# A change to a kernel

A Trainium2 kernel in Tile for eight cores. Each change is traced through the code before it is run; then its result is given, and at the end why.

## The inputs

From the reference program:

~~~python
D_MODEL = 2048
BATCH = 1
SEQ = 256
DEPTH = 1
HEAD_DIM = 64
N_NSA_HEADS = D_MODEL // (2 * HEAD_DIM)
N_NSA_KV = N_NSA_HEADS // 4
NSA_HPG = N_NSA_HEADS // N_NSA_KV
N_SB_HEADS = D_MODEL // (4 * HEAD_DIM)
N_FOX_HEADS = D_MODEL // (4 * HEAD_DIM)
MIX_WIDTH = (N_NSA_HEADS + N_SB_HEADS + N_FOX_HEADS) * HEAD_DIM
CMP_LEN = 32
CMP_STRIDE = 16
SLC_LEN = 64
SLC_TOPK = 8
WINDOW = 512
Q_BLOCK = 128
N_GROUPS = 4
EXPERTS_PER_GROUP = 4
N_EXPERTS = N_GROUPS * EXPERTS_PER_GROUP
INNER_TOPK = 2
D_FF_EXPERT = D_MODEL // 8
ALPHA = (2 * DEPTH) ** 0.25
BETA_INIT = (8 * DEPTH) ** -0.25
EPS = 1e-5
NEG_BIG = -1e30
SEL_BONUS = 1e6
NSA_Q_W = N_NSA_HEADS * HEAD_DIM
NSA_KV_W = N_NSA_KV * HEAD_DIM
SB_W = N_SB_HEADS * HEAD_DIM
FOX_W = N_FOX_HEADS * HEAD_DIM
PROJ_SIZES = (NSA_Q_W, NSA_KV_W, NSA_KV_W, NSA_KV_W, NSA_KV_W, NSA_KV_W, NSA_KV_W, 3 * N_NSA_HEADS, SB_W, SB_W, SB_W, FOX_W, FOX_W, FOX_W, N_FOX_HEADS)
V_PARTS = (2, 4, 6, 10, 13)
F32 = jnp.float32
~~~

The reference program's inputs, by name, type and shape, before any split over the cores:

~~~text
x: bfloat16 [1, 256, 2048]
w_in: bfloat16 [1, 2048, 5688]
cmp_pos_k: bfloat16 [1, 32, 64]
cmp_w1_k: bfloat16 [1, 32, 64, 64]
cmp_w2_k: bfloat16 [1, 64, 64]
cmp_pos_v: bfloat16 [1, 32, 64]
cmp_w1_v: bfloat16 [1, 32, 64, 64]
cmp_w2_v: bfloat16 [1, 64, 64]
fox_forget_bias: bfloat16 [1, 8]
norm_nsa: bfloat16 [1, 1024]
norm_sb: bfloat16 [1, 512]
norm_fox: bfloat16 [1, 512]
w_out: bfloat16 [1, 2048, 2048]
ln1_g: bfloat16 [1, 2048]
ln1_b: bfloat16 [1, 2048]
router_group_w: bfloat16 [1, 2048, 4]
router_group_b: bfloat16 [1, 4]
router_expert_w: bfloat16 [1, 2048, 16]
router_expert_b: bfloat16 [1, 16]
expert_w_gate: bfloat16 [1, 16, 2048, 256]
expert_w_up: bfloat16 [1, 16, 2048, 256]
expert_w_down: bfloat16 [1, 16, 256, 2048]
ln2_g: bfloat16 [1, 2048]
ln2_b: bfloat16 [1, 2048]
~~~

## The kernel

This version passes the check below.

~~~python
import contextlib
import numpy as np
import ml_dtypes
from concourse import mybir, bass
BF = mybir.dt.bfloat16
F32 = mybir.dt.float32
ACT = mybir.ActivationFunctionType
ALU = mybir.AluOpType
AX = mybir.AxisListType
GROUP = [list(range(8))]
ALPHA = 2.0 ** 0.25
EPS = 1e-5
NEG = -1e30
CORES = ("core_a", "core_b", "hbm")
C_NQ, C_CK, C_CV, C_SK, C_SV, C_WK, C_WV, C_NG = 0, 1024, 1280, 1536, 1792, 2048, 2304, 2560
C_SBQ, C_SBK, C_SBV, C_FQ, C_FK, C_FV, C_FF = 2608, 3120, 3632, 4144, 4656, 5168, 5680
def input_shard_spec():
    return {
        "w_out": (None, None, CORES),
        "fox_forget_bias": (None, CORES),
        "norm_sb": (None, CORES),
        "norm_fox": (None, CORES),
        "expert_w_gate": (None, CORES, None, None),
        "expert_w_up": (None, CORES, None, None),
        "expert_w_down": (None, None, None, CORES),
    }
def _consts():
    p = np.arange(128)
    ident = np.eye(128)
    causal = np.where(p[None, :] > p[:, None], NEG, 0.0)
    strict_t = np.where(p[:, None] >= p[None, :], NEG, 0.0)
    u = (p[:, None] <= p[None, :]).astype(np.float64)
    nl = -(p[:, None] >= p[None, :]).astype(np.float64)
    t = np.arange(256).reshape(2, 128).T
    n = np.arange(16)
    cmask = np.where(16 * n[None, None, :] + 31 > t[:, :, None], NEG, 0.0)
    valid = 0.5 * (t >= 31)
    ak = np.zeros((128, 256))
    ak[:3] = np.arange(256)[None, :]
    ae = np.zeros((128, 16))
    ae[:3] = (16 * n + 31)[None, :]
    ae[:3, 15] = 0
    iota1 = np.tile(np.arange(1, 129)[None, :], (128, 1))
    cb = np.concatenate([ident, causal, strict_t, u, nl, cmask.reshape(128, 32), iota1, valid], axis=1)
    aug = np.concatenate([ak[:3], ae[:3]], axis=1)
    sl = np.zeros((8, 3, 1024), dtype=np.float64)
    own = np.zeros((8, 34))
    for c in range(8):
        for h in range(4):
            s = float(np.float32(2.0 ** (-8.0 * (4 * (c // 2) + h + 1) / 16)))
            for i in range(3):
                hi = float(np.asarray(s).astype(ml_dtypes.bfloat16))
                sl[c, i, h * 256:(h + 1) * 256] = hi
                s -= hi
        for e in range(2):
            own[c, e * 16 + 2 * c + e] = 1.0
        own[c, 32] = 1 - c % 2
        own[c, 33] = c % 2
    e3 = np.eye(3)
    return cb.astype(ml_dtypes.bfloat16), aug.astype(ml_dtypes.bfloat16), e3.astype(np.float32), sl.astype(ml_dtypes.bfloat16), own.astype(np.float32)
def kernel(tc, ins, outs):
    nc = tc.nc
    cb_np, aug_np, e3_np, sl_np, own_np = _consts()
    aug_d = nc.inline_tensor(aug_np, name="aug")
    e3_d = nc.inline_tensor(e3_np, name="e3")
    cb_d = nc.inline_tensor(cb_np, name="cb")
    sl_d = nc.inline_tensor(sl_np, name="slopes")
    own_d = nc.inline_tensor(own_np, name="ownm")
    V, S, T, G = nc.vector, nc.scalar, nc.tensor, nc.gpsimd
    D = nc.sync
    w_in = ins["w_in"][0].rearrange("(k p) c -> p k c", p=128)
    x_d = ins["x"][0]
    S.preload_act_table_set("natural_log_exp_and_others")
    pid = nc.sync.partition_id()
    grp = pid // 2
    par = pid % 2
    with contextlib.ExitStack() as st:
        pool = st.enter_context(tc.sbuf_pool(name="sb", bufs=1))
        pp = st.enter_context(tc.psum_pool(name="ps", bufs=2))
        st.enter_context(tc.manual_schedule(engines={mybir.EngineType.PE, mybir.EngineType.DVE, mybir.EngineType.Activation, mybir.EngineType.Pool}))
        def sb(shape, dt, name, tag=None):
            return pool.tile(shape, dt, name=name, tag=tag or name)
        def ps(shape, dt, tag):
            return pp.tile(shape, dt, name=tag, tag=tag)
        xs = sb([128, 2, 2048], BF, "xs", "big0")
        cb = sb([128, cb_np.shape[1]], BF, "cb")
        x_v = x_d.rearrange("(t p) c -> p t c", p=128)
        D.dma_start(out=xs[:, :, 0:1024], in_=x_v[:, :, 0:1024])
        D.dma_start(out=cb[:], in_=cb_d[:, :])
        D.dma_start(out=xs[:, :, 1024:2048], in_=x_v[:, :, 1024:2048])
        ident = cb[:, 0:128]
        causal = cb[:, 128:256]
        strict_t = cb[:, 256:384]
        cmask = cb[:, 640:672]
        iota1 = cb[:, 672:800]
        ub = cb[:, 384:512]
        cf = sb([128, 384], F32, "cf")
        ones2 = sb([128, 256], F32, "ones2")
        onesb = sb([128, 128], BF, "onesb")
        zb = sb([128, 512], BF, "zb")
        V.memset(zb[:], 0.0)
        def warm(n, N=256):
            wt = ps([128, 512], F32, "pp")
            for _ in range(n):
                T.matmul(wt[:, 0:N], zb[:, 0:128], zb[:, 0:N], start=True, stop=True)
        warm(18)
        validf = sb([128, 2], F32, "validf")
        epst = sb([128, 1], F32, "epst")
        G.memset(ones2[:, 0:128], 1.0)
        G.memset(ones2[:, 128:256], -1.0)
        G.memset(onesb[:], 1.0)
        G.memset(epst[:], EPS)
        G.tensor_copy(cf[:, 0:128], ident)
        G.tensor_copy(cf[:, 128:384], cb[:, 384:640])
        G.tensor_copy(validf[:], cb[:, 800:802])
        identf, f_u, f_nl = cf[:, 0:128], cf[:, 128:256], cf[:, 256:384]
        f_one, f_none = ones2[:, 0:128], ones2[:, 128:256]
        def wdma(t_ap, cols, off):
            D.dma_start(out=t_ap, in_=w_in[:, :, bass.ds(off, cols)])
        w_q = sb([128, 16, 256], BF, "w_q", "wq")
        wdma(w_q[:], 256, C_NQ + grp * 256)
        w_k = sb([128, 16, 64], BF, "w_k")
        wdma(w_k[:], 64, C_SK + par * 512 + grp * 64)
        qT = sb([67, 4, 256], BF, "qT")
        kT = sb([67, 256], BF, "kT")
        kcT = sb([67, 16], BF, "kcT")
        qF = sb([67, 256], BF, "qF")
        kF = sb([67, 256], BF, "kF")
        e3 = sb([67, 3], F32, "e3")
        G.memset(qF[64:67, :], 1.0)
        D.dma_start(out=qT[64:67].rearrange("p h t -> p (h t)"), in_=sl_d[bass.ds(pid, 1), :, :].rearrange("a r c -> (a r) c"))
        D.dma_start(out=kT[64:67, :], in_=aug_d[:, 0:256])
        D.dma_start(out=kcT[64:67, :], in_=aug_d[:, 256:272])
        D.dma_start(out=e3[64:67, :], in_=e3_d[:, :])
        w_v1 = sb([128, 16, 80], BF, "w_v1")
        wdma(w_v1[:, :, 0:64], 64, C_SV + par * 512 + grp * 64)
        wdma(w_v1[:, :, 64:76], 12, C_NG + grp * 12)
        wdma(w_v1[:, :, 76:77], 1, C_FF + pid)
        fb = sb([128, 1], BF, "fb")
        D.dma_start(out=fb[:], in_=ins["fox_forget_bias"][0].partition_broadcast(128))
        own = sb([128, 34], F32, "own")
        D.dma_start(out=own[:], in_=own_d[bass.ds(pid, 1), :].rearrange("a c -> (a c)").partition_broadcast(128))
        def wload2(off0, off1, name, tag):
            t = sb([128, 16, 128], BF, name, tag)
            wdma(t[:, :, 0:64], 64, off0)
            wdma(t[:, :, 64:128], 64, off1)
            return t
        posr = sb([32, 2, 64], BF, "posr")
        for i, s in enumerate("kv"):
            D.dma_start(out=posr[:, i, :], in_=ins["cmp_pos_" + s][0])
        w_c = wload2(C_CK + grp * 64, C_CV + grp * 64, "w_c", "wt0")
        cw1 = sb([128, 2, 16, 64], BF, "cw1")
        cw2 = sb([64, 2, 64], BF, "cw2")
        for i, s in enumerate("kv"):
            for half in range(2):
                D.dma_start(out=cw1[half * 64:half * 64 + 64, i, :, :],
                            in_=ins["cmp_w1_" + s][0, half * 16:half * 16 + 16].rearrange("l d e -> d l e"))
            D.dma_start(out=cw2[:, i, :], in_=ins["cmp_w2_" + s][0])
        w_sb = wload2(C_SBQ + pid * 64, C_SBK + pid * 64, "w_sb", "wt1")
        w_f = wload2(C_FQ + pid * 64, C_FK + pid * 64, "w_f", "wt2")
        w_v2 = sb([128, 16, 128], BF, "w_v2", "wt3")
        wdma(w_v2[:, :, 0:64], 64, C_SBV + pid * 64)
        wdma(w_v2[:, :, 64:128], 64, C_FV + pid * 64)
        ngc = sb([128, 1], BF, "ngc")
        D.dma_start(out=ngc[0:64, :], in_=ins["norm_sb"][0].rearrange("(p o) -> p o", o=1))
        D.dma_start(out=ngc[64:128, :], in_=ins["norm_fox"][0].rearrange("(p o) -> p o", o=1))
        ngr = sb([8, 128], BF, "ngr")
        D.dma_start(out=ngr[:], in_=ins["norm_nsa"][0].rearrange("(k p) -> k p", p=128))
        w_o = sb([128, 2, 8, 256], BF, "w_o")
        wo_d = ins["w_out"][0]
        D.dma_start(out=w_o[:, 0], in_=wo_d[0:1024].rearrange("(r p) c -> p r c", p=128))
        D.dma_start(out=w_o[0:64, 1], in_=wo_d[1024:1536].rearrange("(r p) c -> p r c", p=64))
        xo = sb([128, 2, 256], BF, "xo")
        D.dma_start(out=xo[:], in_=x_v[:, :, bass.ds(pid * 256, 256)])
        D.dma_start(out=w_o[64:128, 1], in_=wo_d[1536:2048].rearrange("(r p) c -> p r c", p=64))
        def gate_dma(t_ap, src_ap):
            G.tensor_copy(t_ap, src_ap)
        xT = sb([128, 16, 256], BF, "xT", "big1")
        for kq in range(4):
            pt = ps([128, 4, 256], BF, "pt")
            for j in range(4):
                k = kq * 4 + j
                for tt in range(2):
                    T.transpose(pt[:, j, tt * 128:(tt + 1) * 128], xs[:, tt, k * 128:(k + 1) * 128], ident)
            if kq % 2 == 0:
                V.tensor_copy(xT[:, kq * 4:kq * 4 + 4, :], pt[:])
            else:
                S.copy(xT[:, kq * 4:kq * 4 + 4, :], pt[:])
        def projT(w, M=128, c0=0):
            acc = ps([128, 256], F32, "pp")
            for k in range(16):
                T.matmul(acc[0:M, :], w[:, k, c0:c0 + M], xT[:, k, :], start=(k == 0), stop=(k == 15))
            return acc
        def qk_pair(w, qd, kd):
            a = projT(w)
            V.tensor_scalar(qd, a[0:64, :], 0.125, None, op0=ALU.mult)
            S.copy(kd, a[64:128, :])
        def projN(w, c0, N):
            acc = ps([128, 2, 256], F32, "pp")
            for tt in range(2):
                for k in range(16):
                    T.matmul(acc[:, tt, 0:N], xT[:, k, tt * 128:(tt + 1) * 128], w[:, k, c0:c0 + N], start=(k == 0), stop=(k == 15))
            return acc
        for i in range(2):
            a = projT(w_q, 128, i * 128)
            V.tensor_scalar(qT[0:64, 2 * i], a[0:64], 0.125, None, op0=ALU.mult)
            S.mul(qT[0:64, 2 * i + 1], a[64:128], 0.125)
        a = projT(w_k, 64)
        S.copy(kT[0:64], a[0:64])
        nm = sb([128, 2, 4], F32, "nm")
        rs = sb([128, 2, 4], F32, "rs")
        PTs = []
        def scores(pr):
            sA = ps([128, 2, 256], F32, "sc")
            sB = ps([128, 2, 128], F32, "sc")
            for h in range(2):
                hh = 2 * pr + h
                T.matmul(sA[:, h, :], qT[:, hh, 128:256], kT[:, :], start=True, stop=False)
                T.matmul(sA[:, h, 128:256], ident, causal, start=False, stop=True)
            for h in range(2):
                hh = 2 * pr + h
                T.matmul(sB[:, h, :], qT[:, hh, 0:128], kT[:, 0:128], start=True, stop=False)
                T.matmul(sB[:, h, :], ident, causal, start=False, stop=True)
            P = sb([128, 6, 128], BF, f"P{pr}")
            V.reduce_max(nm[:, 1, 2 * pr:2 * pr + 2], sA[:], axis=AX.X, negate=True)
            V.reduce_max(nm[:, 0, 2 * pr:2 * pr + 2], sB[:], axis=AX.X, negate=True)
            for h in range(2):
                hh = 2 * pr + h
                S.activation(P[:, 2 + 2 * h:4 + 2 * h, :].rearrange("p a b -> p (a b)"), sA[:, h, :], ACT.Exp, bias=nm[:, 1, hh:hh + 1], accum_out=rs[:, 1, hh:hh + 1])
            for h in range(2):
                hh = 2 * pr + h
                S.activation(P[:, h, :], sB[:, h, :], ACT.Exp, bias=nm[:, 0, hh:hh + 1], accum_out=rs[:, 0, hh:hh + 1])
            return P
        def ptrans(pr, P):
            ptp = ps([128, 6, 128], BF, "pt")
            for i in range(6):
                T.transpose(ptp[:, i, :], P[:, i, :], ident)
            PT = sb([128, 6, 128], BF, f"PT{pr}")
            V.tensor_copy(PT[:, 0:3], ptp[:, 0:3])
            S.copy(PT[:, 3:6], ptp[:, 3:6])
            return PT
        def pv(PT):
            po = ps([128, 2, 2, 64], F32, "po")
            for h in range(2):
                T.matmul(po[:, 0, h, :], PT[:, h, :], v1[:, 0, :], start=True, stop=True)
            for h in range(2):
                T.matmul(po[:, 1, h, :], PT[:, 2 + 2 * h, :], v1[:, 0, :], start=True, stop=False)
                T.matmul(po[:, 1, h, :], PT[:, 3 + 2 * h, :], v1[:, 1, :], start=False, stop=True)
            return po
        a = projN(w_v1, 0, 77)
        P0 = scores(0)
        v1 = sb([128, 2, 64], BF, "v1")
        gt = sb([128, 2, 12], F32, "gt")
        fz = sb([128, 2], F32, "fz")
        fa = sb([128, 2], F32, "fa")
        nlf = sb([128, 2], F32, "nlf")
        V.tensor_copy(v1[:], a[:, :, 0:64])
        S.activation(gt[:], a[:, :, 64:76], ACT.Exp, scale=-1.0)
        V.tensor_tensor(fz[:], a[:, :, 76], fb[:].to_broadcast([128, 2]), op=ALU.add)
        S.activation(fa[:], fz[:], ACT.Abs)
        S.activation(fa[:], fa[:], ACT.Exp, scale=-1.0)
        S.activation(fa[:], fa[:], ACT.Ln, bias=1.0)
        V.tensor_scalar(gt[:], gt[:], 1.0, None, op0=ALU.add)
        V.reciprocal(gt[:], gt[:])
        V.tensor_scalar(fz[:], fz[:], -1.0, 0.0, op0=ALU.mult, op1=ALU.max)
        V.tensor_tensor(nlf[:], fz[:], fa[:], op=ALU.add)
        posT = sb([128, 32], F32, "posT")
        pst = ps([128, 32], BF, "pt")
        T.transpose(pst[:], posr[:].rearrange("l i d -> l (i d)"), ident[0:32, 0:32])
        V.tensor_copy(posT[:], pst[:])
        x2 = sb([128, 2, 16, 16], BF, "x2")
        a = projT(w_c)
        av = a[:].rearrange("p (n l) -> p n l", l=16)
        P1 = scores(1)
        for i in range(2):
            src = slice(64 * i, 64 * i + 64)
            for half in range(2):
                V.tensor_tensor(x2[64 * half:64 * half + 64, i, 0:15, :], av[src, half:half + 15, :],
                                posT[src, 16 * half:16 * half + 16].unsqueeze(1).to_broadcast([64, 15, 16]), op=ALU.add)
        cps = ps([67, 256], F32, "po")
        n3 = [nlf[:, t_:t_ + 1].to_broadcast([128, 3]) for t_ in range(2)]
        T.matmul(cps[64:67, 0:128], n3[0], f_u, start=True, stop=True)
        T.matmul(cps[64:67, 128:256], n3[0], f_one, start=True, stop=False)
        T.matmul(cps[64:67, 128:256], n3[1], f_u, start=False, stop=True)
        c1 = sb([128, 3, 256], F32, "c1")
        cbh = sb([67, 3, 256], BF, "cbh")
        r3 = slice(64, 67)
        S.copy(c1[r3, 0], cps[r3])
        for i_ in range(3):
            G.tensor_copy(cbh[r3, i_], c1[r3, i_])
            if i_ < 2:
                G.tensor_tensor(c1[r3, i_ + 1], c1[r3, i_], cbh[r3, i_], op=ALU.subtract)
        G.tensor_scalar(c1[r3, 0], cbh[r3, 0], e3[r3, 0:1], None, op0=ALU.mult)
        G.tensor_scalar(c1[r3, 1], cbh[r3, 1], e3[r3, 1:2], None, op0=ALU.mult)
        G.tensor_scalar(c1[r3, 2], cbh[r3, 2], e3[r3, 2:3], None, op0=ALU.mult)
        G.tensor_tensor(c1[r3, 0], c1[r3, 0], c1[r3, 1], op=ALU.add)
        G.tensor_tensor(kF[r3], c1[r3, 0], c1[r3, 2], op=ALU.add)
        PTs.append(ptrans(0, P0))
        hps = ps([64, 2, 16], F32, "po")
        for i in range(2):
            for l in range(16):
                T.matmul(hps[:, i, 0:15], cw1[:, i, l, :], x2[:, i, 0:15, l], start=(l == 0), stop=(l == 15))
        hx = sb([64, 2, 15], F32, "hx")
        hg = sb([64, 2, 15], F32, "hg")
        hT = sb([64, 15], BF, "hT")
        hTv = sb([64, 4, 32], BF, "hTv")
        G.memset(hTv[:], 0.0)
        V.tensor_copy(hx[:], hps[:, :, 0:15])
        V.tensor_tensor(hg[:], hx[:], hx[:], op=ALU.mult)
        V.tensor_scalar(hg[:], hg[:], 0.044715, 1.0, op0=ALU.mult, op1=ALU.add)
        V.tensor_tensor(hg[:], hg[:], hx[:], op=ALU.mult)
        S.activation(hg[:], hg[:], ACT.Exp, scale=-2.0 * 0.7978845608028654)
        gtv = gt[:].rearrange("p t (h j) -> p t h j", j=3)
        gsel = sb([128, 2, 4], F32, "gsel")
        gsl2 = sb([128, 2, 4], F32, "gsl2")
        V.tensor_scalar(gsel[:], gtv[:, :, :, 1], own[:, 32:33], None, op0=ALU.mult)
        V.tensor_scalar(gsl2[:], gtv[:, :, :, 2], own[:, 33:34], None, op0=ALU.mult)
        V.tensor_tensor(gsel[:], gsel[:], gsl2[:], op=ALU.add)
        V.tensor_scalar(hg[:], hg[:], 1.0, None, op0=ALU.add)
        V.reciprocal(hg[:], hg[:])
        V.tensor_tensor(hT[:], hg[:, 0], hx[:, 0], op=ALU.mult)
        V.tensor_tensor(hTv[:, :, 0:15], hg[:, 1].unsqueeze(1).to_broadcast([64, 4, 15]), hx[:, 1].unsqueeze(1).to_broadcast([64, 4, 15]), op=ALU.mult)
        vc = sb([128, 4, 64], BF, "vc")
        G.memset(vc[:], 0.0)
        PTs.append(ptrans(1, P1))
        V.reciprocal(rs[:], rs[:])
        V.tensor_tensor(rs[:], rs[:], gsel[:], op=ALU.mult)
        qS = sb([64, 256], BF, "qS")
        kS = sb([64, 256], BF, "kS")
        qk_pair(w_sb, qS[:], kS[:])
        kps = ps([64, 16], F32, "po")
        vps = ps([128, 64], F32, "po")
        T.matmul(kps[:, 0:15], cw2[:, 0, :], hT[:], start=True, stop=True)
        T.matmul(vps[:], hTv[:].rearrange("p h n -> p (h n)"), cw2[:, 1, :], start=True, stop=True)
        V.tensor_copy(kcT[0:64, 0:15], kps[:, 0:15])
        for h in range(4):
            hp = slice(32 * h, 32 * h + 32)
            (V.tensor_copy if h % 2 else S.copy)(vc[hp, h, :], vps[hp, :])
        def zmm(t, final):
            T.matmul(t[:, 0:256], kS[:, 0:128], qS[:, :], start=True, stop=False)
            T.matmul(t[:, 0:128], ident, strict_t, start=False, stop=final)
            T.matmul(t[:, 256:384], kS[:, 128:256], qS[:, 128:256], start=True, stop=False)
            T.matmul(t[:, 256:384], ident, strict_t, start=False, stop=final)
        zA = ps([128, 384], F32, "sc")
        zmm(zA, True)
        sp = sb([128, 384], F32, "sp")
        sa = sb([128, 384], F32, "sa")
        S.activation(sa[:], zA[:], ACT.Abs)
        S.activation(sa[:], sa[:], ACT.Exp, scale=-1.0)
        S.activation(sa[:], sa[:], ACT.Ln, bias=1.0)
        on = sb([128, 2, 4, 64], F32, "on")
        for pr in range(2):
            po = pv(PTs[pr])
            hs = slice(2 * pr, 2 * pr + 2)
            V.tensor_tensor(on[:, :, hs], po[:], rs[:, :, hs].unsqueeze(3).to_broadcast([128, 2, 2, 64]), op=ALU.mult)
        sC = ps([128, 2, 4, 16], F32, "sc")
        for tt in range(2):
            for h in range(4):
                o = sC[:, tt, h, 0:15]
                T.matmul(o, qT[:, h, tt * 128:(tt + 1) * 128], kcT[:, 0:15], start=True, stop=False)
                T.matmul(o, ident, cmask[:, tt * 16:tt * 16 + 15], start=False, stop=True)
        cm = sb([128, 2, 4], F32, "cm")
        cs = sb([128, 2, 4], F32, "cs")
        ce = sb([128, 2, 4, 15], F32, "ce")
        pc = sb([128, 2, 4, 32], BF, "pc")
        G.memset(pc[:], 0.0)
        V.reduce_max(cm[:], sC[:, :, :, 0:15], axis=AX.X)
        V.tensor_tensor(ce[:], sC[:, :, :, 0:15], cm[:].unsqueeze(3).to_broadcast([128, 2, 4, 15]), op=ALU.subtract)
        S.activation(ce[:], ce[:], ACT.Exp)
        V.tensor_copy(pc[:, :, :, 0:15], ce[:])
        V.reduce_sum(cs[:], ce[:], axis=AX.X)
        V.reciprocal(cs[:], cs[:])
        V.tensor_tensor(cs[:], cs[:], gtv[:, :, :, 0], op=ALU.mult)
        V.tensor_tensor(cs[:], cs[:], validf[:].unsqueeze(2).to_broadcast([128, 2, 4]), op=ALU.mult)
        qk_pair(w_f, qF[0:64], kF[0:64])
        pcT = sb([128, 2, 128], BF, "pcT")
        ptc = ps([128, 2, 128], BF, "pt")
        for tt in range(2):
            T.transpose(ptc[:, tt, :], pc[:, tt].rearrange("p h n -> p (h n)"), ident)
        V.tensor_copy(pcT[:], ptc[:])
        poc = ps([128, 2, 4, 64], F32, "po")
        for tt in range(2):
            T.matmul(poc[:, tt].rearrange("p h d -> p (h d)"), pcT[:, tt, :], vc[:].rearrange("p h d -> p (h d)"), start=True, stop=True)
        obn = sb([128, 2, 256], BF, "obn")
        oc = sb([128, 2, 4, 64], F32, "oc")
        V.tensor_tensor(oc[:], poc[:], cs[:].unsqueeze(3).to_broadcast([128, 2, 4, 64]), op=ALU.mult)
        V.scalar_tensor_tensor(sp[:], zA[:], 0.0, sa[:], op0=ALU.max, op1=ALU.add)
        V.tensor_tensor(obn[:].rearrange("p t (h d) -> p t h d", h=4), oc[:], on[:], op=ALU.add)
        mine1a = sb([128, 2, 256], BF, "mine1a")
        ev1a = sb([128, 8, 2, 256], BF, "ev1a", "big2")
        mine1b = sb([128, 132], F32, "mine1b")
        mine1bb = mine1b[:, 0:128].bitcast(BF)
        st1 = mine1b[:, 128:132]
        ev1b = sb([128, 8, 132], F32, "ev1b")
        AG = "R p f -> S p R f"
        wgu = [sb([128, 16, 512], BF, f"wgu{e}") for e in range(2)]
        def egate(e, i, q, gate):
            gate_dma(wgu[e][0:1, 8 * q, 256 * i:256 * i + 1], gate)
        def eload(e, i, q):
            src = ins[("expert_w_gate", "expert_w_up")[i]][0, e].rearrange("(k p) c -> p k c", p=128)
            D.dma_start(out=wgu[e][:, 8 * q:8 * q + 8, 256 * i:256 * i + 256], in_=src[:, 8 * q:8 * q + 8])
        with tc.collective(replica_groups=GROUP, shared_outs=[ev1a[:], ev1b[:]], sems=2) as cc:
            zB = ps([128, 384], F32, "sc")
            T.matmul(zB[:, 0:256], kS[:, 0:128], qS[:, :], start=True, stop=False)
            T.matmul(zB[:, 0:128], ident, strict_t, start=False, stop=False)
            T.matmul(zB[:, 0:256], f_nl, sp[:, 0:256], start=False, stop=False)
            T.matmul(zB[:, 128:256], f_none, sp[:, 256:384], start=False, stop=True)
            T.matmul(zB[:, 256:384], kS[:, 128:256], qS[:, 128:256], start=True, stop=False)
            T.matmul(zB[:, 256:384], ident, strict_t, start=False, stop=False)
            T.matmul(zB[:, 256:384], f_nl, sp[:, 256:384], start=False, stop=True)
            pot = ps([128, 2, 256], BF, "pt")
            for ch in range(2):
                for tt in range(2):
                    T.transpose(pot[:, ch, tt * 128:(tt + 1) * 128], obn[:, tt, ch * 128:(ch + 1) * 128], ident)
            V.tensor_copy(mine1a[:], pot[:])
            inc = cc.remote_dma_broadcast_einops(ev1a[:].rearrange("p r t c -> p r (t c)"), mine1a[:].rearrange("p t c -> p (t c)"), remote_sem=cc.sems[0], repeat=AG)
            cc.wait_inc(cc.sems[0], inc, acquire=[ev1a[:]])
            pn = ps([128, 8], BF, "pt")
            T.transpose(pn[:], ngr[:], ident[0:8, 0:8])
            ngn = sb([128, 8], F32, "ngn")
            V.tensor_copy(ngn[:], pn[:])
            for k in range(8):
                G.tensor_scalar(w_o[:, 0, k], w_o[:, 0, k], ngn[:, k:k + 1], None, op0=ALU.mult)
            sF = ps([128, 384], F32, "sc")
            T.matmul(sF[:, 0:128], qF[:, 0:128], kF[:, 0:128], start=True, stop=False)
            T.matmul(sF[:, 0:128], ident, causal, start=False, stop=True)
            T.matmul(sF[:, 128:384], qF[:, 128:256], kF[:, :], start=True, stop=False)
            T.matmul(sF[:, 256:384], ident, causal, start=False, stop=True)
            fm = sb([128, 2], F32, "fm")
            fs = sb([128, 2], F32, "fs")
            PF = sb([128, 3, 128], BF, "PF")
            aT = sb([128, 384], BF, "aT")
            S.activation(aT[:], zB[:], ACT.Exp)
            V.reduce_max(fm[:, 1:2], sF[:, 128:384], axis=AX.X, negate=True)
            V.reduce_max(fm[:, 0:1], sF[:, 0:128], axis=AX.X, negate=True)
            S.activation(PF[:, 1:3, :].rearrange("p a b -> p (a b)"), sF[:, 128:384], ACT.Exp, bias=fm[:, 1:2], accum_out=fs[:, 1:2])
            S.activation(PF[:, 0, :], sF[:, 0:128], ACT.Exp, bias=fm[:, 0:1], accum_out=fs[:, 0:1])
            v2 = sb([128, 2, 128], BF, "v2")
            a = projN(w_v2, 0, 128)
            V.tensor_copy(v2[:], a[:, :, 0:128])
            pos_ = ps([128, 2, 64], F32, "po")
            T.matmul(pos_[:, 0, :], aT[:, 0:128], v2[:, 0, 0:64], start=True, stop=True)
            T.matmul(pos_[:, 1, :], aT[:, 128:256], v2[:, 0, 0:64], start=True, stop=False)
            T.matmul(pos_[:, 1, :], aT[:, 256:384], v2[:, 1, 0:64], start=False, stop=True)
            ptf = ps([128, 3, 128], BF, "pt")
            for i in range(3):
                T.transpose(ptf[:, i, :], PF[:, i, :], ident)
            PFT = sb([128, 3, 128], BF, "PFT")
            V.tensor_copy(PFT[:], ptf[:])
            ob = sb([128, 2, 128], BF, "ob")
            junk = sb([128, 64], F32, "junk")
            V.tensor_copy(ob[:, :, 0:64], pos_[:])
            for tt in range(2):
                S.activation(junk[:], ob[:, tt, 0:64], ACT.Square, scale=512.0 ** -0.5, accum_out=st1[:, tt * 2:tt * 2 + 1])
            pof = ps([128, 2, 64], F32, "po")
            T.matmul(pof[:, 0, :], PFT[:, 0, :], v2[:, 0, 64:128], start=True, stop=True)
            T.matmul(pof[:, 1, :], PFT[:, 1, :], v2[:, 0, 64:128], start=True, stop=False)
            T.matmul(pof[:, 1, :], PFT[:, 2, :], v2[:, 1, 64:128], start=False, stop=True)
            V.reciprocal(fs[:], fs[:])
            V.tensor_tensor(ob[:, :, 64:128], pof[:], fs[:].unsqueeze(2).to_broadcast([128, 2, 64]), op=ALU.mult)
            for tt in range(2):
                S.activation(junk[:], ob[:, tt, 64:128], ACT.Square, scale=512.0 ** -0.5, accum_out=st1[:, tt * 2 + 1:tt * 2 + 2])
            ngf = sb([128, 1], F32, "ngf")
            V.tensor_copy(ngf[:], ngc[:])
            pob = ps([128, 256], BF, "pt")
            for tt in range(2):
                T.transpose(pob[:, tt * 128:(tt + 1) * 128], ob[:, tt, :], ident)
            V.tensor_scalar(mine1bb, pob[:], ngf[:], None, op0=ALU.mult)
            inc = cc.remote_dma_broadcast_einops(ev1b[:], mine1b[:], remote_sem=cc.sems[1], repeat=AG)
            cc.wait_inc(cc.sems[1], inc, acquire=[ev1b[:]])
            egate(0, 0, 0, mine1bb[0:1, 0:1])
            egate(0, 0, 1, mine1bb[0:1, 0:1])
            egate(0, 1, 0, mine1bb[0:1, 0:1])
            egate(0, 1, 1, mine1bb[0:1, 0:1])
            egate(1, 0, 0, mine1bb[0:1, 0:1])
        gbr = sb([32, 128], BF, "gbr")
        gpk = sb([128, 2, 16], BF, "gpk")
        rgw = sb([128, 16, 4], BF, "rgw")
        rew = sb([128, 16, 16], BF, "rew")
        ow = sb([128, 2, 20], BF, "ow")
        rb = sb([128, 20], BF, "rb")
        lno = sb([128, 3, 256], BF, "lno")
        lgo = sb([2, 128], BF, "lgo")
        D.dma_start(out=rgw[:], in_=ins["router_group_w"][0].rearrange("(p k) c -> p k c", p=128))
        D.dma_start(out=rew[:], in_=ins["router_expert_w"][0].rearrange("(p k) c -> p k c", p=128))
        D.dma_start(out=gpk[:, 0, :], in_=ins["ln1_g"][0].rearrange("(p k) -> p k", p=128))
        D.dma_start(out=gpk[:, 1, :], in_=ins["ln1_b"][0].rearrange("(p k) -> p k", p=128))
        D.dma_start(out=lgo[:], in_=ins["ln1_g"][0, bass.ds(pid * 256, 256)].rearrange("(j p) -> j p", j=2))
        D.dma_start(out=ow[:, :, 0:4], in_=ins["router_group_w"][0, bass.ds(pid * 256, 256)].rearrange("(j p) c -> p j c", j=2))
        D.dma_start(out=ow[:, :, 4:20], in_=ins["router_expert_w"][0, bass.ds(pid * 256, 256)].rearrange("(j p) c -> p j c", j=2))
        D.dma_start(out=gbr[0:16, :], in_=ins["ln1_g"][0].rearrange("(k p) -> k p", p=128))
        D.dma_start(out=gbr[16:32, :], in_=ins["ln1_b"][0].rearrange("(k p) -> k p", p=128))
        D.dma_start(out=rb[:, 0:4], in_=ins["router_group_b"][0].partition_broadcast(128))
        D.dma_start(out=rb[:, 4:20], in_=ins["router_expert_b"][0].partition_broadcast(128))
        for i, nm_ in enumerate(("ln1_g", "ln1_b", "ln2_g")):
            D.dma_start(out=lno[:, i, :], in_=ins[nm_][0, bass.ds(pid * 256, 256)].partition_broadcast(128))
        gb2 = sb([2, 2048], BF, "gb2")
        D.dma_start(out=gb2[0:1, :], in_=ins["ln2_g"][0].unsqueeze(0))
        D.dma_start(out=gb2[1:2, :], in_=ins["ln2_b"][0].unsqueeze(0))
        ev1 = ev1b[:].bitcast(BF)
        for e, i, q in ((0, 0, 0), (0, 0, 1), (0, 1, 0), (0, 1, 1), (1, 0, 0)):
            eload(e, i, q)
        pgb = ps([128, 34], BF, "pt")
        T.transpose(pgb[:, 0:32], gbr[:], ident[0:32, 0:32])
        T.transpose(pgb[:, 32:34], lgo[:], ident[0:2, 0:2])
        gbb = sb([128, 2, 16], BF, "gbb")
        gof = sb([128, 2], F32, "gof")
        V.tensor_copy(gbb[:].rearrange("p i k -> p (i k)"), pgb[:, 0:32])
        V.tensor_copy(gof[:], pgb[:, 32:34])
        gpf = sb([128, 2, 16], F32, "gpf")
        rwf = sb([128, 20, 16], F32, "rwf")
        grw = sb([128, 2, 20, 16], F32, "grw")
        grs = sb([128, 2, 20], F32, "grs")
        owf = sb([128, 2, 20], F32, "owf")
        lnf = sb([128, 3, 256], F32, "lnf", "c1")
        G.tensor_copy(gpf[:], gpk[:])
        G.tensor_copy(rwf[:, 0:4], rgw[:].rearrange("p k c -> p c k"))
        G.tensor_copy(rwf[:, 4:20], rew[:].rearrange("p k c -> p c k"))
        for i in range(2):
            G.tensor_tensor(grw[:, i], rwf[:], gpf[:, i, :].unsqueeze(1).to_broadcast([128, 20, 16]), op=ALU.mult)
        G.tensor_tensor(owf[:], ow[:], gof[:].unsqueeze(2).to_broadcast([128, 2, 20]), op=ALU.mult)
        xoT = ps([128, 2, 256], BF, "pt")
        for j in range(2):
            for tt in range(2):
                T.transpose(xoT[:, j, tt * 128:(tt + 1) * 128], xo[:, tt, j * 128:(j + 1) * 128], ident)
        xa = sb([128, 2, 256], F32, "xa")
        S.mul(xa[:], xoT[:], ALPHA)
        nsum = sb([128, 4, 512], BF, "nsum")
        nsq = sb([128, 4, 512], BF, "nsq")
        e1 = ev1a[:].rearrange("p (g b) t c -> p g b (t c)", b=2)
        nsv = nsum[:].rearrange("p g (t c) -> p (g t) c", c=256)
        nqv = nsq[:].rearrange("p g (t c) -> p (g t) c", c=256)
        for q in range(2):
            gs = slice(2 * q, 2 * q + 2)
            V.tensor_tensor(nsum[:, gs], e1[:, gs, 0], e1[:, gs, 1], op=ALU.add)
            S.activation(nsq[:, gs], nsum[:, gs], ACT.Square, scale=1.0 / 32)
        warm(16)
        m0 = ps([128, 2, 256], F32, "pt")
        for j in range(2):
            for k in range(8):
                T.matmul(m0[:, j, :], w_o[:, 0, k, j * 128:(j + 1) * 128], nsv[:, k, :], start=(k == 0), stop=(k == 7))
        ssn = ps([128, 256], F32, "po")
        for k in range(8):
            T.matmul(ssn[:], onesb[:], nqv[:, k, :], start=(k == 0), stop=(k == 7))
        rinn = sb([128, 256], F32, "rinn")
        S.activation(rinn[:], ssn[:], ACT.Ln, bias=epst[:])
        S.activation(rinn[:], rinn[:], ACT.Exp, scale=-0.5)
        mine2 = [sb([128, 256], BF, f"mine2{t_}") for t_ in range(2)]
        ev2 = [sb([128, 8, 256], BF, f"ev2{t_}", ("cw1", "ev21")[t_]) for t_ in range(2)]
        mine3 = sb([128, 2, 26], F32, "mine3")
        ev3 = sb([128, 8, 52], F32, "ev3")
        ccol = sb([128, 2, 4, 2], F32, "ccol")
        crow = sb([2, 2, 512], BF, "crow")
        def wsums(e):
            pc_ = ps([128, 4, 2], F32, "po")
            for g4 in range(4):
                for k in range(16):
                    T.matmul(pc_[:, g4, :], wgu[e][:, k, g4 * 128:(g4 + 1) * 128], gbb[:, :, k], start=(k == 0), stop=(k == 15))
            V.tensor_copy(ccol[:, e], pc_[:])
        def wrows(e):
            pr_ = ps([2, 512], F32, "po")
            for g4 in range(4):
                T.transpose(pr_[:, g4 * 128:(g4 + 1) * 128], ccol[:, e, g4, :], identf)
            V.tensor_copy(crow[:, e, :], pr_[:])
        def bcast(dst, col):
            T.matmul(dst, col.to_broadcast([128, 128]), identf, start=True, stop=True)
        with tc.collective(replica_groups=GROUP, shared_outs=[ev2[0][:], ev2[1][:], ev3[:]], sems=3) as cc:
            rinv = sb([128, 4], F32, "rinv")
            V.reduce_sum(rinv[:], ev1b[:, :, 128:132].rearrange("p r s -> p s r"), axis=AX.X)
            S.activation(rinv[:], rinv[:], ACT.Ln, bias=epst[:])
            S.activation(rinv[:], rinv[:], ACT.Exp, scale=-0.5)
            rT = sb([128, 2, 256], F32, "rT")
            V.tensor_tensor(rT[:], m0[:], rinn[:].unsqueeze(1).to_broadcast([128, 2, 256]), op=ALU.mult)
            V.tensor_tensor(rT[:], rT[:], xa[:], op=ALU.add)
            V.reduce_sum(grs[:], grw[:], axis=AX.X)
            gb = ps([128, 40], F32, "po")
            T.matmul(gb[:], f_one, grs[:].rearrange("p i c -> p (i c)"), start=True, stop=True)
            GB = sb([128, 2, 20], F32, "GB")
            V.tensor_copy(GB[:, 0, :], gb[:, 0:20])
            V.tensor_tensor(GB[:, 1, :], gb[:, 20:40], rb[:], op=ALU.add)
            mj = []
            for j in range(2):
                m1 = ps([128, 256], F32, "sc")
                m2 = ps([128, 256], F32, "pp")
                for k in range(8):
                    T.matmul(m1[:], w_o[0:64, 1, k, j * 128:(j + 1) * 128], ev1[0:64, k, 0:256], start=(k == 0), stop=(k == 7))
                    T.matmul(m2[:], w_o[64:128, 1, k, j * 128:(j + 1) * 128], ev1[64:128, k, 0:256], start=(k == 0), stop=(k == 7))
                mj.append((m1, m2))
            rbc = ps([128, 2, 2, 128], F32, "po")
            for sg_ in range(2):
                for tt in range(2):
                    bcast(rbc[:, sg_, tt, :], rinv[:, tt * 2 + sg_:tt * 2 + sg_ + 1])
            rB = sb([128, 2, 256], F32, "rB", "on")
            S.copy(rB[:, 0], rbc[:, 0].rearrange("p t c -> p (t c)"))
            V.tensor_copy(rB[:, 1], rbc[:, 1].rearrange("p t c -> p (t c)"))
            tmp = sb([128, 2, 256], F32, "tmp", "oc")
            for j in range(2):
                m1, m2 = mj[j]
                V.tensor_tensor(tmp[:, 0], m1[:], rB[:, 0], op=ALU.mult)
                V.tensor_tensor(rT[:, j], rT[:, j], tmp[:, 0], op=ALU.add)
                V.tensor_tensor(tmp[:, 1], m2[:], rB[:, 1], op=ALU.mult)
                V.tensor_tensor(rT[:, j], rT[:, j], tmp[:, 1], op=ALU.add)
                S.mul(mine2[j][:], rT[:, j], gof[:, j:j + 1])
                inc = cc.remote_dma_broadcast_einops(ev2[j][:], mine2[j][:], remote_sem=cc.sems[j], repeat=AG)
                cc.wait_inc(cc.sems[j], inc, acquire=[ev2[j][:]])
            ptr = ps([128, 2, 256], F32, "pt")
            pl = ps([128, 2, 20], F32, "po")
            for j in range(2):
                for tt in range(2):
                    T.transpose(ptr[:, tt, j * 128:(j + 1) * 128], rT[:, j, tt * 128:(tt + 1) * 128], identf)
            for tt in range(2):
                for j in range(2):
                    T.matmul(pl[:, tt, :], rT[:, j, tt * 128:(tt + 1) * 128], owf[:, j, :], start=(j == 0), stop=(j == 1))
            r = sb([128, 2, 256], F32, "r")
            for tt in range(2):
                V.bn_stats(mine3[:, tt, 0:6], ptr[:, tt])
            V.tensor_copy(mine3[:, :, 6:26], pl[:])
            S.copy(r[:], ptr[:])
            inc = cc.remote_dma_broadcast_einops(ev3[:], mine3[:].rearrange("p t c -> p (t c)"), remote_sem=cc.sems[2], repeat=AG)
            cc.wait_inc(cc.sems[2], inc, acquire=[ev3[:]])
        wd_d = ins["expert_w_down"][0].rearrange("e (f p) c -> p e f c", p=128)
        wd = [sb([128, 4, 2, 256], BF, f"wd{q}", f"wt{q}") for q in range(4)]
        for i, q in ((0, 1), (1, 0), (1, 1)):
            egate(1, i, q, mine3[0:1, 0, 0:1])
            eload(1, i, q)
        for q in range(4):
            gate_dma(wd[q][0:1, 0, 0, 0:1], mine3[0:1, 0, 0:1])
            D.dma_start(out=wd[q][:], in_=wd_d[:, 4 * q:4 * q + 4])
        murow = sb([2, 256], BF, "murow")
        G4 = [(0, 0), (1, 0), (0, 1), (1, 1)]
        acc = []
        for e in range(2):
            acc.append([ps([128, 2, 256], F32, "pp"), ps([128, 2, 256], F32, "sc")])
        def gu(e, f, i, j, first):
            for r_ in range(8):
                c0 = i * 256 + f * 128
                T.matmul(acc[e][f][:, i, :], wgu[e][:, 2 * r_ + j, c0:c0 + 128], ev2[j][:, r_, :], start=(first and r_ == 0 and i == 0), stop=False)
        def corr(e, f):
            for i in range(2):
                c0 = i * 256 + f * 128
                T.matmul(acc[e][f][:, i, :], crow[:, e, c0:c0 + 128], murow[:], start=False, stop=(i == 1))
        for j in range(2):
            for i, f in G4:
                gu(0, f, i, j, j == 0)
        def ln_stats(ev, name, n):
            mv = sb([128, n, 2], F32, name + "mv")
            g = sb([128, n, 8, 6], F32, name + "g")
            V.tensor_copy(g[:], ev.rearrange("p r t c -> p t r c"))
            for tt in range(n):
                V.bn_aggr(mv[:, tt, :], g[:, tt].rearrange("p r c -> p (r c)"))
            rstd = sb([128, n], F32, name + "rstd")
            nmr = sb([128, n], F32, name + "nmr")
            lnv = sb([128, n], F32, name + "lnv")
            S.activation(lnv[:], mv[:, :, 1], ACT.Ln, bias=epst[:])
            S.activation(rstd[:], lnv[:], ACT.Exp, scale=-0.5)
            V.scalar_tensor_tensor(nmr[:], mv[:, :, 0], -1.0, rstd[:], op0=ALU.mult, op1=ALU.mult)
            return mv, lnv, rstd, nmr
        ev3v = ev3[:].rearrange("p r (t c) -> p r t c", t=2)
        mv, lnv, rstd, nmr = ln_stats(ev3v[:, :, :, 0:6], "l1", 2)
        ms = sb([128, 2, 2], F32, "ms")
        V.tensor_scalar(ms[:, :, 0], mv[:, :, 0], -1.0, None, op0=ALU.mult)
        S.activation(ms[:, :, 1], lnv[:], ACT.Exp, scale=0.5)
        lg = sb([128, 2, 20], F32, "lg")
        V.reduce_sum(lg[:], ev3v[:, :, :, 6:26].rearrange("p r t c -> p t c r"), axis=AX.X)
        for tt in range(2):
            V.scalar_tensor_tensor(lg[:, tt], lg[:, tt], rstd[:, tt:tt + 1], GB[:, 1, :], op0=ALU.mult, op1=ALU.add)
            V.scalar_tensor_tensor(lg[:, tt], GB[:, 0, :], nmr[:, tt:tt + 1], lg[:, tt], op0=ALU.mult, op1=ALU.add)
        gm = sb([128, 2], F32, "gm")
        oh = sb([128, 2, 4], F32, "oh")
        ge = sb([128, 2, 4], F32, "ge")
        gw = sb([128, 2], F32, "gw")
        V.reduce_max(gm[:], lg[:, :, 0:4], axis=AX.X)
        V.tensor_tensor(ge[:], lg[:, :, 0:4], gm[:].unsqueeze(2).to_broadcast([128, 2, 4]), op=ALU.subtract)
        V.tensor_scalar(oh[:], ge[:], 0.0, -1e30, op0=ALU.is_lt, op1=ALU.mult)
        S.activation(ge[:], ge[:], ACT.Exp)
        em = sb([128, 2, 4, 4], F32, "em")
        V.tensor_tensor(em[:], lg[:, :, 4:20].rearrange("p t (g e) -> p t g e", g=4), oh[:].unsqueeze(3).to_broadcast([128, 2, 4, 4]), op=ALU.add)
        m8 = sb([128, 2, 8], F32, "m8")
        emf = em[:].rearrange("p t g e -> p t (g e)")
        for tt in range(2):
            V.max(m8[:, tt, :], emf[:, tt])
        w2 = sb([128, 2, 2], F32, "w2")
        V.tensor_tensor(w2[:, :, 1], m8[:, :, 1], m8[:, :, 0], op=ALU.subtract)
        S.activation(w2[:, :, 1], w2[:, :, 1], ACT.Exp)
        S.preload_act_table_set("silu_and_others")
        ownv = own[:, 0:32].rearrange("p (a b) -> p a b", a=2)
        mk = sb([128, 2, 16], F32, "mk")
        V.tensor_tensor(mk[:], emf, m8[:, :, 1:2].to_broadcast([128, 2, 16]), op=ALU.is_ge)
        V.reduce_sum(gw[:], ge[:], axis=AX.X)
        V.tensor_scalar(w2[:, :, 0], w2[:, :, 1], 1.0, None, op0=ALU.add)
        V.tensor_tensor(gw[:], gw[:], w2[:, :, 0], op=ALU.mult)
        V.reciprocal(w2[:, :, 0], gw[:])
        V.tensor_tensor(w2[:, :, 1], w2[:, :, 1], w2[:, :, 0], op=ALU.mult)
        dw = sb([128, 2], F32, "dw")
        gx = sb([128, 2, 2, 16], F32, "gx")
        eq = sb([128, 2, 16], F32, "eq")
        rows = sb([128, 2, 3], F32, "rows")
        V.tensor_tensor(dw[:], w2[:, :, 0], w2[:, :, 1], op=ALU.subtract)
        for tt in range(2):
            V.tensor_scalar(eq[:, tt], emf[:, tt], m8[:, tt, 0:1], dw[:, tt:tt + 1], op0=ALU.is_equal, op1=ALU.mult)
            V.scalar_tensor_tensor(eq[:, tt], mk[:, tt], w2[:, tt, 1:2], eq[:, tt], op0=ALU.mult, op1=ALU.add)
        for e in range(2):
            V.tensor_tensor(gx[:, :, e, :], eq[:], ownv[:, e].unsqueeze(1).to_broadcast([128, 2, 16]), op=ALU.mult)
        V.reduce_sum(rows[:, :, 1:3], gx[:], axis=AX.X)
        V.tensor_tensor(rows[:, :, 1:3], rows[:, :, 1:3], rstd[:].unsqueeze(2).to_broadcast([128, 2, 2]), op=ALU.mult)
        V.tensor_copy(rows[:, :, 0], rstd[:])
        wsums(0)
        wsums(1)
        wrows(0)
        wrows(1)
        pms = ps([2, 256], F32, "pt")
        for tt in range(2):
            T.transpose(pms[:, tt * 128:(tt + 1) * 128], ms[:, tt, :], identf)
        V.tensor_copy(murow[:], pms[:])
        B3 = sb([128, 3, 256], F32, "B3")
        for i in range(3):
            pB = ps([128, 256], F32, ("pt", "po")[i % 2])
            for tt in range(2):
                bcast(pB[:, tt * 128:(tt + 1) * 128], rows[:, tt, i:i + 1])
            (S.copy if i % 2 else V.tensor_copy)(B3[:, i], pB[:])
        ev4t = [sb([128, 2, 8, 256], BF, f"ev4{e}", ("wq", "big2")[e]) for e in range(2)]
        ev4 = [[ev4t[e][:, f] for f in range(2)] for e in range(2)]
        with tc.collective(replica_groups=GROUP, shared_outs=[ev4t[0][:], ev4t[1][:]], sems=4) as cc:
            def finish_expert(e, f):
                corr(e, f)
                A = acc[e][f]
                sg = sb([128, 256], F32, f"sg{e}{f}", f"sg{f}")
                su = sb([128, 256], F32, f"su{e}{f}", f"su{f}")
                hid = sb([128, 256], BF, f"hid{e}{f}", f"hid{f}")
                V.tensor_tensor(sg[:], A[:, 0], B3[:, 0], op=ALU.mult)
                S.activation(sg[:], sg[:], ACT.Silu)
                V.tensor_tensor(su[:], A[:, 1], B3[:, 1 + e], op=ALU.mult)
                V.tensor_tensor(hid[:], su[:], sg[:], op=ALU.mult)
                s_ = cc.sems[2 * e + f]
                inc = cc.remote_dma_broadcast_einops(ev4[e][f], hid[:], remote_sem=s_, repeat=AG)
                cc.wait_inc(s_, inc, acquire=[ev4[e][f]])
            finish_expert(0, 0)
            finish_expert(0, 1)
            for f in range(2):
                for i in range(2):
                    for j in range(2):
                        gu(1, f, i, j, j == 0)
                finish_expert(1, f)
        S.preload_act_table_set("natural_log_exp_and_others")
        G.tensor_copy(lnf[:], lno[:])
        ho = sb([128, 2, 256], F32, "ho")
        for tt in range(2):
            G.tensor_scalar(ho[:, tt], r[:, tt], rstd[:, tt:tt + 1], nmr[:, tt:tt + 1], op0=ALU.mult, op1=ALU.add)
            G.tensor_tensor(ho[:, tt], ho[:, tt], lnf[:, 0], op=ALU.mult)
            G.tensor_tensor(ho[:, tt], ho[:, tt], lnf[:, 1], op=ALU.add)
        r2 = sb([128, 2, 256], F32, "r2")
        mine5 = [sb([128, 134], F32, f"mine5{t_}") for t_ in range(2)]
        ev5 = [sb([128, 8, 134], F32, f"ev5{t_}") for t_ in range(2)]
        y = [sb([128, 2048], BF, f"y{t_}", ("y0", "nsum")[t_]) for t_ in range(2)]
        od = outs[0][0].rearrange("(t p) c -> p t c", p=128)
        py = [ps([128, 256], F32, "po") for _ in range(2)]
        def down(e, f, tt):
            for rr in range(8):
                T.matmul(py[tt][:], ev4[e][f][:, rr, tt * 128:(tt + 1) * 128], wd[rr // 2][:, (rr % 2) * 2 + e, f, :],
                         start=(e == 0 and f == 0 and rr == 0), stop=(e == 1 and f == 1 and rr == 7))
        with tc.collective(replica_groups=GROUP, shared_outs=[ev5[0][:], ev5[1][:]], sems=2) as cc:
            def send5(tt):
                V.scalar_tensor_tensor(r2[:, tt], ho[:, tt], ALPHA, py[tt][:], op0=ALU.mult, op1=ALU.add)
                V.bn_stats(mine5[tt][:, 128:134], r2[:, tt])
                V.tensor_tensor(mine5[tt][:, 0:128].bitcast(BF), r2[:, tt], lnf[:, 2], op=ALU.mult)
                inc = cc.remote_dma_broadcast_einops(ev5[tt][:], mine5[tt][:], remote_sem=cc.sems[tt], repeat=AG)
                cc.wait_inc(cc.sems[tt], inc, acquire=[ev5[tt][:]])
            for e, f, tt in ((0, 0, 0), (0, 0, 1), (0, 1, 0), (0, 1, 1), (1, 0, 0), (1, 1, 0)):
                down(e, f, tt)
            send5(0)
            down(1, 0, 1)
            down(1, 1, 1)
            send5(1)
        ms2 = sb([128, 2, 2], F32, "ms2")
        mrow2 = sb([2, 2, 128], BF, "mrow2")
        rs2 = []
        pfs = {}
        def stats2(tt):
            mv2, lnv2, rstd2, _ = ln_stats(ev5[tt][:, :, 128:134].unsqueeze(2), f"l2{tt}", 1)
            rs2.append(rstd2)
            V.tensor_scalar(ms2[:, tt, 0:1], mv2[:, :, 0], -1.0, None, op0=ALU.mult)
            S.activation(ms2[:, tt, 1:2], lnv2[:], ACT.Exp, scale=0.5)
            pm2 = ps([2, 128], F32, "po")
            T.transpose(pm2[:], ms2[:, tt, :], identf)
            V.tensor_copy(mrow2[:, tt], pm2[:])
        def sums(tt, q):
            u = ev5[tt][:].bitcast(BF)[:, :, 0:256]
            c = slice(q * 512, q * 512 + 512)
            pf = ps([128, 512], F32, ("pp", "sc", "pt", "pp")[q])
            T.matmul(pf[:], ident, u[:, 2 * q:2 * q + 2, :], start=True, stop=False)
            T.matmul(pf[:], mrow2[:, tt], gb2[:, c], start=False, stop=True)
            pfs[tt, q] = pf
        def evac(tt, q):
            c = slice(q * 512, q * 512 + 512)
            if q % 2:
                V.tensor_scalar(y[tt][:, c], pfs[tt, q][:], rs2[tt][:, 0:1], None, op0=ALU.mult)
                D.dma_start(out=od[:, tt, c.start - 512:c.stop], in_=y[tt][:, c.start - 512:c.stop])
            else:
                S.mul(y[tt][:, c], pfs[tt, q][:], rs2[tt][:, 0:1])
        warm(24)
        stats2(0)
        for q in range(4):
            sums(0, q)
        evac(0, 0)
        evac(0, 1)
        stats2(1)
        evac(0, 2)
        evac(0, 3)
        for q in range(4):
            sums(1, q)
            evac(1, q)
~~~

## The check

Each version is built for the chip and then run in the instruction-level simulator with its race detector on. The run must end, and the outputs must be finite and agree with the reference within bounds. A version can fail by a data race, a semaphore race, a deadlock, NaN or inf, wrong values, a read of memory that it has not written, or a refusal by the build. The simulator fills memory that was never written with NaN and refuses most reads of bytes that still belong to an earlier tile. Tile gives a tile its slot at its first write; tiles of one tag take their slots in the order in which the code first writes them, while other ready work may be reordered; a deadlock over slots is found when the kernel is built.

## Change 1, to the kernel above

~~~diff
--- before.py
+++ after.py
@@ -106,6 +106,12 @@
         warm(18)
         validf = sb([128, 2], F32, "validf")
         epst = sb([128, 1], F32, "epst")
+        hTv = sb([64, 4, 32], BF, "hTv")
+        G.memset(hTv[:], 0.0)
+        vc = sb([128, 4, 64], BF, "vc")
+        G.memset(vc[:], 0.0)
+        pc = sb([128, 2, 4, 32], BF, "pc")
+        G.memset(pc[:], 0.0)
         G.memset(ones2[:, 0:128], 1.0)
         G.memset(ones2[:, 128:256], -1.0)
         G.memset(onesb[:], 1.0)
@@ -303,8 +309,6 @@
         hx = sb([64, 2, 15], F32, "hx")
         hg = sb([64, 2, 15], F32, "hg")
         hT = sb([64, 15], BF, "hT")
-        hTv = sb([64, 4, 32], BF, "hTv")
-        G.memset(hTv[:], 0.0)
         V.tensor_copy(hx[:], hps[:, :, 0:15])
         V.tensor_tensor(hg[:], hx[:], hx[:], op=ALU.mult)
         V.tensor_scalar(hg[:], hg[:], 0.044715, 1.0, op0=ALU.mult, op1=ALU.add)
@@ -320,8 +324,6 @@
         V.reciprocal(hg[:], hg[:])
         V.tensor_tensor(hT[:], hg[:, 0], hx[:, 0], op=ALU.mult)
         V.tensor_tensor(hTv[:, :, 0:15], hg[:, 1].unsqueeze(1).to_broadcast([64, 4, 15]), hx[:, 1].unsqueeze(1).to_broadcast([64, 4, 15]), op=ALU.mult)
-        vc = sb([128, 4, 64], BF, "vc")
-        G.memset(vc[:], 0.0)
         PTs.append(ptrans(1, P1))
         V.reciprocal(rs[:], rs[:])
         V.tensor_tensor(rs[:], rs[:], gsel[:], op=ALU.mult)
@@ -362,8 +364,6 @@
         cm = sb([128, 2, 4], F32, "cm")
         cs = sb([128, 2, 4], F32, "cs")
         ce = sb([128, 2, 4, 15], F32, "ce")
-        pc = sb([128, 2, 4, 32], BF, "pc")
-        G.memset(pc[:], 0.0)
         V.reduce_max(cm[:], sC[:, :, :, 0:15], axis=AX.X)
         V.tensor_tensor(ce[:], sC[:, :, :, 0:15], cm[:].unsqueeze(3).to_broadcast([128, 2, 4, 15]), op=ALU.subtract)
         S.activation(ce[:], ce[:], ACT.Exp)
@@ -419,8 +419,6 @@
             T.transpose(pn[:], ngr[:], ident[0:8, 0:8])
             ngn = sb([128, 8], F32, "ngn")
             V.tensor_copy(ngn[:], pn[:])
-            for k in range(8):
-                G.tensor_scalar(w_o[:, 0, k], w_o[:, 0, k], ngn[:, k:k + 1], None, op0=ALU.mult)
             sF = ps([128, 384], F32, "sc")
             T.matmul(sF[:, 0:128], qF[:, 0:128], kF[:, 0:128], start=True, stop=False)
             T.matmul(sF[:, 0:128], ident, causal, start=False, stop=True)
@@ -433,6 +431,8 @@
             S.activation(aT[:], zB[:], ACT.Exp)
             V.reduce_max(fm[:, 1:2], sF[:, 128:384], axis=AX.X, negate=True)
             V.reduce_max(fm[:, 0:1], sF[:, 0:128], axis=AX.X, negate=True)
+            for k in range(8):
+                V.tensor_scalar(w_o[:, 0, k], w_o[:, 0, k], ngn[:, k:k + 1], None, op0=ALU.mult)
             S.activation(PF[:, 1:3, :].rearrange("p a b -> p (a b)"), sF[:, 128:384], ACT.Exp, bias=fm[:, 1:2], accum_out=fs[:, 1:2])
             S.activation(PF[:, 0, :], sF[:, 0:128], ACT.Exp, bias=fm[:, 0:1], accum_out=fs[:, 0:1])
             v2 = sb([128, 2, 128], BF, "v2")
@@ -783,13 +783,15 @@
             pm2 = ps([2, 128], F32, "po")
             T.transpose(pm2[:], ms2[:, tt, :], identf)
             V.tensor_copy(mrow2[:, tt], pm2[:])
-        def sums(tt, q):
+        def ident_part(tt, qs):
             u = ev5[tt][:].bitcast(BF)[:, :, 0:256]
-            c = slice(q * 512, q * 512 + 512)
-            pf = ps([128, 512], F32, ("pp", "sc", "pt", "pp")[q])
-            T.matmul(pf[:], ident, u[:, 2 * q:2 * q + 2, :], start=True, stop=False)
-            T.matmul(pf[:], mrow2[:, tt], gb2[:, c], start=False, stop=True)
-            pfs[tt, q] = pf
+            for q in qs:
+                pf = ps([128, 512], F32, ("pp", "sc", "pt", "pp")[q])
+                T.matmul(pf[:], ident, u[:, 2 * q:2 * q + 2, :], start=True, stop=False)
+                pfs[tt, q] = pf
+        def row_part(tt):
+            for q in range(4):
+                T.matmul(pfs[tt, q][:], mrow2[:, tt], gb2[:, q * 512:q * 512 + 512], start=False, stop=True)
         def evac(tt, q):
             c = slice(q * 512, q * 512 + 512)
             if q % 2:
@@ -797,15 +799,17 @@
                 D.dma_start(out=od[:, tt, c.start - 512:c.stop], in_=y[tt][:, c.start - 512:c.stop])
             else:
                 S.mul(y[tt][:, c], pfs[tt, q][:], rs2[tt][:, 0:1])
-        warm(24)
+        warm(10)
+        ident_part(0, range(4))
         stats2(0)
-        for q in range(4):
-            sums(0, q)
+        row_part(0)
         evac(0, 0)
         evac(0, 1)
+        ident_part(1, range(3))
         stats2(1)
         evac(0, 2)
         evac(0, 3)
+        ident_part(1, (3,))
+        row_part(1)
         for q in range(4):
-            sums(1, q)
             evac(1, q)
~~~

### Trace

1. The diff, hunk by hunk.
 - Early setup: `hTv` ([64,4,32] BF), `vc` ([128,4,64] BF) and `pc` ([128,2,4,32] BF) are created and zeroed on Pool just after `epst` is named.
 - Three later hunks remove those same creations and memsets.
 - First collective: eight `G.tensor_scalar` calls on `w_o[:, 0, k]` go, and eight `V.tensor_scalar` calls appear after the two `V.reduce_max` of `sF`.
 - Tail: `sums` splits into `ident_part` (start=True, tags pp, sc, pt, pp) and `row_part` (start=False, stop=True).
 - Tail calls: `warm(24)` becomes `warm(10)`, and the identity matmuls are issued before `stats2`, but for q=3 of tt=1.

2. Moved memsets. Does a name get rebound between the new place and its use? `sb` is defined above, and `hTv`, `vc`, `pc` are assigned nowhere else; `pc_` in `wsums` is another name with PSUM tag "po". Tags equal the names and are unique, with bufs=1, so no earlier tile holds these bytes and the space total is unchanged.

3. Do the zeros still precede the partial writes? `hTv[:, :, 0:15]` is written by V, leaving columns 15..31 zero for the `vps` matmul. `vc[hp, h, :]` fills four 32-row diagonal blocks, and the rest must be zero for the `poc` matmul. `pc[:, :, :, 0:15]` leaves 15..31 zero for the transposes. Each memset covers the whole tile and comes earlier in code, so the write-after-write edge is tracked by Tile. Nothing else writes these tiles in between.

4. Pool order at the start: three memsets now stand before `ones2`, `onesb`, `epst` and the `cf` copies. They need no input, so they cannot block; the effect here is lateness of what stands behind them on Pool, `cf` included.

5. `V.tensor_scalar(w_o[:, 0, k], w_o[:, 0, k], ngn[:, k:k + 1], None, op0=ALU.mult)`. Operands: [128,256] bf16 in SBUF in place, and a [128,1] fp32 pointer scalar in SBUF. The Trainium skill's Vector engine page allows a [P,1] scalar at its own dtype, so fp32 beside bf16 data is legal. Could the in-place form go wrong in a two-port mode, where the second port starts half-way? Input and output are the same pattern, so each port rewrites only the elements that it read; the hazard described there needs a shifted overlap. All operands start at partition 0, which leaves no quadrant mismatch between them.

6. Who feeds it? `ngn` is written by `V.tensor_copy(ngn[:], pn[:])` earlier on the same engine. Queue order alone would not make that read safe, but Tile tracks the RAW pair and places the wait. `w_o[:, 0]` comes from a sync DMA issued in setup, whose tile is fresh. k=0, 4 and 7 touch disjoint 256-column rows, each once. The reader is the `m0` matmul loop, after the collective, which now depends on V in place of Pool.

7. Can V stall in a cycle there? The eight V instructions sit before `V.tensor_copy(v2[:], ...)`. They wait for a load and for `ngn`; that load waits on nothing V does later. ACT's `PF` exponentials need `fm`, produced by the reduces in front. No cycle forms.

8. Waits lost with the removed Pool block: Pool no longer waits for `w_o`'s load and `ngn`. Pool's next printed `G` call is in `egate`, reading `mine1bb` and writing fresh `wgu` tiles. Those carry their own edge on V's `mine1bb` write, and `eload` its own edge on `egate`. Nothing borrowed the deleted waits. How the collective helper uses its queue is not printed, but its sends and `wait_inc` calls are unchanged.

9. Tail, pp tag. First writes in code order after `acc[0][0]` and `acc[1][0]`: the warm tile, (0,0), (0,3), (1,0), (1,3). With two slots A and B: warm A, (0,0) B, (0,3) A once the warm matmuls end, (1,0) B once `evac(0, 0)` has read, (1,3) A once `evac(0, 3)` has read. Is each release ahead of its demand? `evac(0, 0)` is in the code before `ident_part(1, range(3))`, and `evac(0, 3)` before `ident_part(1, (3,))`. That explains the held-back q=3: issuing it with range(4) before `evac(0, 3)` would block PE, but here it is placed after.

10. The cross-engine chain: PE runs ident(1,0..2), then the `pm2` transpose of `stats2(1)`, then ident(1,3). `evac(0, 2)` on ACT and `evac(0, 3)` on V follow `stats2(1)` in their queues. V's `mrow2[:, 1]` copy needs that transpose; the transpose needs V and ACT statistics plus PE's ident(1,0..2). Those need only `evac(0, 0)` and the second slots of sc and pt, all earlier. Progress is possible in the first round: ident(0,0..3) needs only old accumulators read in `finish_expert`. sc holds (0,1),(1,1), and pt holds (0,2),(1,2), one slot each. po gives `pm2` the slots of `py[0]` and `py[1]`, both read in `send5`.

11. Accumulation with an interval between start and finish: could another start=True clear a bit in an open bank? The Trainium skill's PSUM page says `first_mm` clears the whole 2 KiB bank on the quadrants written. Each [128,512] fp32 tile is exactly 512×4 = 2048 bytes, one bank. Open at once for tt=0 are pp B, sc, pt, pp A; `pm2` is in po. For tt=1 they are again four separate banks. `row_part` therefore adds onto set bits in all 512 columns, and the sum equals the earlier one.

12. Reads by PE before `stats2`: `u` views `ev5[tt]` as [128,8,268] bf16, columns 0:256, and q=3 takes blocks 6:8. The bytes arrive under `cc.wait_inc(cc.sems[tt], inc, acquire=[ev5[tt][:]])`, earlier in code, so PE gets its own edge. `ev2` is likewise acquired and read directly by PE in `gu`. `mrow2[:, tt]` is written in `stats2(tt)` before `row_part(tt)`: 0 then 0, 1 then 1. `rs2[0]` is appended before `evac(0, 0)` and `rs2[1]` before `evac(1, q)`.

13. `warm(10)` writes a tile nobody reads, and `zb` is set since the start. Only clock warmth changes.

14. Weighing: no fault was found. The riskiest new access is ident(1,3) reusing the bank of (0,3); the preceding `evac(0, 3)` call closes it. Next is the V scaling of `w_o`, closed by tracked edges to `m0`. The forecast is a pass, with small residual doubt about unprinted collective internals.

Verdict before the run: it passes the check (chance of passing: 93 in 100).

### Result

The version passed the check.

## Why change 1 passed

A near version deadlocked:

~~~text
concourse.bass_interp.DeadlockException: Deadlock detected!
Tile po_1523 (needed by I-1524, InstMatmult from kernel.py::784) is waiting for a slot of tag 'po' (without tag= or offset=, a tile's tag is its name) of pool 'ps' (bufs=2); all of that tag's slots are held by po_1479, po_1509.
If the tiles on a line above must be live at the same time, raise bufs= for their tag or give some of them another tag.
Core 0, ins I-1525, InstTensorCopy from kernel.py::785 deadlocked waiting for instruction I-1524, InstMatmult from kernel.py::784 to complete in instruction I-1525
[cut]
~~~

From that version to this one:

~~~diff
--- before.py
+++ after.py
@@ -784,8 +784,8 @@
             T.transpose(pm2[:], ms2[:, tt, :], identf)
             V.tensor_copy(mrow2[:, tt], pm2[:])
-        def ident_part(tt):
+        def ident_part(tt, qs):
             u = ev5[tt][:].bitcast(BF)[:, :, 0:256]
-            for q in range(4):
-                pf = ps([128, 512], F32, ("pp", "sc", "pt", "po")[q])
+            for q in qs:
+                pf = ps([128, 512], F32, ("pp", "sc", "pt", "pp")[q])
                 T.matmul(pf[:], ident, u[:, 2 * q:2 * q + 2, :], start=True, stop=False)
                 pfs[tt, q] = pf
@@ -801,13 +801,14 @@
                 S.mul(y[tt][:, c], pfs[tt, q][:], rs2[tt][:, 0:1])
         warm(10)
-        ident_part(0)
+        ident_part(0, range(4))
         stats2(0)
         row_part(0)
         evac(0, 0)
         evac(0, 1)
-        ident_part(1)
+        ident_part(1, range(3))
         stats2(1)
         evac(0, 2)
         evac(0, 3)
+        ident_part(1, (3,))
         row_part(1)
         for q in range(4):
~~~

The easiest place to break is the tail, where tile 1's identity matmuls are issued before tile 0's banks are all evacuated. The engines keep program order here and each tag has two slots, so a tile must not wait for a reader that sits behind an instruction depending on that tile. That rule comes from the code and the message.

`ident_part(1, (3,))` after `evac(0, 3)` keeps it, here with tag "pp" for q=3. "pp" then runs warm, (0,0), (0,3), (1,0), (1,3). (1,0) reuses the slot that `evac(0, 0)` frees and (1,3) the one that `evac(0, 3)` frees, both earlier in code. "po" is left to `pm2`.

The near version put q=3 in "po" and issued all four early. Line 784 of that version is `T.transpose(pm2[:], ms2[:, tt, :], identf)`, so po_1523 is a `pm2`. After `py[0]` and `py[1]`, which `send5` reads, its "po" order is (0,3), `pm2` of `stats2(0)`, (1,3), `pm2` of `stats2(1)`. Only the last finds both slots held, so po_1523 is `pm2` of `stats2(1)`, and po_1479 and po_1509 are (0,3) and (1,3). Its transpose I-1524 needs `evac(0, 3)`, a Vector instruction behind the `mrow2` copy I-1525, which waits for I-1524.

Changing only the tag while keeping `range(4)` would make (1,3) wait for `evac(0, 3)` in the same ring (not run).

On a chip. No chip run of this version is shown, and a pass in the simulator leaves that open.

The trace in hindsight. The forecast was right. Steps 9 and 10 decided it: they give the "pp" order, the release before each demand, and the reason q=3 is held back.

Step 10 is false where it says the first round "needs only old accumulators read in `finish_expert`". (0,2) takes a "pt" slot last held by a `pB` tile, evacuated into `B3`, and (0,3) takes the warm tile's slot. Both are freed earlier, so the conclusion stands.

Step 8 rested on unprinted collective internals. The pass settles for the simulator the doubt left there and in step 14. `cc.wait_inc` by default executes nothing and holds no engine; later accesses to the acquired buffers wait.

To carry over. When matmuls are hoisted ahead of a statistics step, list each PSUM tag's tiles in first-write order and check that the reader freeing each reused slot precedes, on its own queue, everything that depends on the new tile.
